# A change to a kernel

A Trainium2 kernel in raw Bass. Each change is traced through the code before it is run; then its result is given, and at the end why.

## The inputs

From the reference program:

~~~python
D_MODEL = 1024
BATCH = 1
SEQ = 512
DEPTH = 1
DEC_BATCH = 1
DEC_SEQ = 512
PAST_LEN = 128
GRID_W = 64
QBLK = 128
D_PLE = 256
EPS = 1e-6
H_A = 4
DH_A = 64
W_A = H_A * 2 * DH_A
H_B = 8
KV_B = 2
REP_B = H_B // KV_B
DH_B = 64
W_B = H_B * DH_B
ROPE_THETA = 10000.0
H_C = 8
DH_C = 64
W_C = H_C * DH_C
NA_ROWS = 8
NA_COLS = 16
T5_BUCKETS = 32
T5_MAX_DIST = 128
IN_SIZES = (
    2 * H_A * DH_A, 2 * H_A * DH_A, W_A, W_A,
    W_B, KV_B * DH_B, KV_B * DH_B, W_B,
    W_C, W_C, W_C, W_C,
    3 * D_MODEL,
)
IN_W = sum(IN_SIZES)
kernel_name = "hybrid_diff_gqa_natten_encoder"
_drawn_inputs = setup_inputs
def setup_inputs(seed: int = 0) -> dict:
    key = jax.random.key(seed)
    ks = jax.random.split(key, 20)
    f32 = jnp.float32
    def nrm(k, shape, scale):
        return jax.random.normal(k, shape, f32) * scale
    return {
        "x_prompt": nrm(ks[0], (BATCH, SEQ, D_MODEL), 1.0),
        "x_sample": nrm(ks[1], (DEC_BATCH, DEC_SEQ, D_MODEL), 1.0),
        "p_prompt": nrm(ks[2], (DEPTH, BATCH, SEQ, D_PLE), 1.0),
        "p_sample": nrm(ks[3], (DEPTH, DEC_BATCH, DEC_SEQ, D_PLE), 1.0),
        "t5_table": nrm(ks[4], (T5_BUCKETS, 2 * H_A), 0.2),
        "pre_norm_g": 1.0 + nrm(ks[5], (DEPTH, D_MODEL), 0.1),
        "w_in": nrm(ks[6], (DEPTH, D_MODEL, IN_W), D_MODEL ** -0.5),
        "lambda_qk": nrm(ks[7], (DEPTH, 4, DH_A), 0.1),
        "subln_g": 1.0 + nrm(ks[8], (DEPTH, 2 * DH_A), 0.1),
        "q_norm_g": 1.0 + nrm(ks[9], (DEPTH, DH_B), 0.1),
        "k_norm_g": 1.0 + nrm(ks[10], (DEPTH, DH_B), 0.1),
        "na_rpb": nrm(ks[11], (DEPTH, H_C, 2 * NA_ROWS - 1, 2 * NA_COLS - 1), 0.2),
        "w_branch_a": nrm(ks[12], (DEPTH, W_A, D_MODEL), W_A ** -0.5),
        "w_branch_b": nrm(ks[13], (DEPTH, W_B, D_MODEL), W_B ** -0.5),
        "w_branch_c": nrm(ks[14], (DEPTH, W_C, D_MODEL), W_C ** -0.5),
        "w_out": nrm(ks[15], (DEPTH, D_MODEL, D_MODEL), D_MODEL ** -0.5),
        "post_norm_g": 1.0 + nrm(ks[16], (DEPTH, D_MODEL), 0.1),
        "w_ple_proj": nrm(ks[17], (DEPTH, D_PLE, D_MODEL), D_PLE ** -0.5),
        "w_ple_gate": nrm(ks[18], (DEPTH, D_MODEL, D_MODEL), D_MODEL ** -0.5),
    }
def setup_inputs(seed=0):
    import zlib
    import numpy as np
    out = dict(_drawn_inputs(seed))
    spreads = {}
    factors = {'q_norm_g': 8.0, 'k_norm_g': 8.0, 'na_rpb': 3.795}
    for name, (base, spread) in spreads.items():
        noise = np.random.default_rng([zlib.crc32(name.encode()), seed]).standard_normal(out[name].shape)
        drawn = base * np.exp(spread * noise) if base else spread * noise
        out[name] = __import__('jax').numpy.asarray(drawn.astype(out[name].dtype))
    for name, factor in factors.items():
        out[name] = (out[name] * factor).astype(out[name].dtype)
    return out
~~~

## The kernel

This version passes the check below. Parts that the changes do not touch are left out, as marked.

~~~python
import concourse.bass as bass
from concourse import mybir
from contextlib import ExitStack
F32 = mybir.dt.float32
F32R = mybir.dt.float32r
ALU = mybir.AluOpType
ACT = mybir.ActivationFunctionType
AX = mybir.AxisListType
P = 128
D = 1024
KC = D // P
TOK = 1024
TILES = TOK // P
GROUPS = 2
SEQ = TOK // GROUPS
# ... lines 16 to 19 left out
HD = 64
UNITS = 4
D_PLE = 256
T5 = 32
REL = 2 * SEQ - 1
ZW = 16 * 6 + 64 * 7 + 16
WIN = (ROWS - 1) * GRID_W + 48
NBIAS = 7 * P
EPS = 1e-6
LAMBDA_INIT = 0.2
SCALE = HD ** -0.5
NEG = -3.0e38
LEAD = 8
# ... lines 33 to 45 left out
N_A = 0
# ... lines 47 to 58 left out
def build_program(nc, w_qkvg_a, w_qg_b, w_qkvg_c, w_gates, w_branch, w_out, w_pg, w_pe,
# ... lines 60 to 62 left out
    with ExitStack() as ctx:
        def sb(name, shape, dt=F32):
            return ctx.enter_context(nc.sbuf_tensor(name, shape, dt))
        def sem(name):
            return ctx.enter_context(nc.semaphore(name))
        h_hi = sb("h_hi", [P, KC, TOK], F32R)
        h_lo = sb("h_lo", [P, KC, TOK], F32R)
# ... lines 70 to 73 left out
        q_hi = sb("q_hi", [P, TOK], F32R)
        q_lo = sb("q_lo", [P, TOK], F32R)
        k_hi = sb("k_hi", [P, TOK], F32R)
        k_lo = sb("k_lo", [P, TOK], F32R)
        v_hi = sb("v_hi", [P, TILES, 3 * HD], F32R)
        v_lo = sb("v_lo", [P, TILES, 3 * HD], F32R)
        vg = sb("vg", [P, TOK])
# ... lines 81 to 83 left out
        tables = sb("tables", [P, 2 * NBIAS + ZW])
        stage = sb("stage", [P, 2, TOK])
        ident = sb("ident", [P, P])
# ... lines 87 to 90 left out
        ps = ctx.enter_context(nc.psum_tensor("ps", [P, 8, 512], F32))
        bias = tables[:, 0:2 * NBIAS].rearrange("p (e n) -> p e n", e=2)
        bias_a = [bias] + [m[:, 2 * i:2 * i + 2, :, :].rearrange("p t k q -> p (t k q)")[:, 0:2 * NBIAS]
                           .rearrange("p (e n) -> p e n", e=2) for i in range(1, UNITS)]
        raw = tables[:, 2 * NBIAS:]
        rope_tab = tables[:, 0:1280]
        rope_buf = tables[:, 1280:1280 + TOK]
        lambda_in = tables[:, 256:256 + 4 * HD]
        neg_half = small[:, 0:1]
        lam = small[:, 1:2]
        subg = small[:, 2:3]
        ones2 = small[:, 4:6]
        lam_sum = small[:, 6:8]
        lam_exp = small[:, 8:10]
        x_ss = small[:, 16:24]
        x_rstd = small[:, 24:32]
        a_ss = small[:, 32:64]
# ... lines 108 to 114 stand in the diff
        f_saved = sem("t5_bias_in_sbuf")
        f_stored = sem("t5_bias_in_dram")
        raw_in = sem("raw_bias_in")
        raw_used = sem("raw_bias_spread")
# ... lines 119 to 121 left out
        w_ready = sem("w_split")
        block_done = sem("block_done")
        half_done = sem("half_block_done")
        qa_hi_done = sem("a_q_hi_done")
        qa_ready = sem("a_q_split")
        ka_hi_done = sem("a_k_hi_done")
        ka_ready = sem("a_k_split")
        va_plain = sem("a_v_plain_saved")
        va_turned = sem("a_v_turned")
        va_hi_done = sem("a_v_hi_done")
        va_ready = sem("a_v_split")
        ga_tanh = sem("a_gate_tanh_done")
        ga_ready = sem("a_gate_ready")
        first_plain = sem("first_b_plain_saved")
# ... lines 136 to 142 stand in the diff
        h_hi_done = sem("h_hi_done")
        h_ready = sem("h_split")
        q_hi_done = sem("q_hi_done")
        q_ready = sem("q_split")
# ... lines 147 to 157 left out
        rope_turned = sem("rope_turned")
        rope_in = sem("rope_tables_in")
        v_zeroed = sem("v_zeroed")
        scores = sem("scores_done")
# ... lines 162 to 166 left out
        p_turned = sem("probs_turned")
        p0_turned = sem("probs_half0_turned")
# ... lines 169 to 172 left out
        mixed = sem("values_mixed")
# ... lines 174 to 198 left out
        out_w_split = sem("w_out_split")
        first_hi_done = sem("first_mt_hi_done")
        first_ready = sem("first_mt_split")
# ... lines 202 to 217 left out
        banks = lambda b: ps[:, b:b + 2, :].rearrange("p b n -> p (b n)")
        flat = lambda t: t[:, :, :].rearrange("p a n -> p (a n)")
        x_row = lambda t: m[:, t, :, :].rearrange("p k q -> p (k q)")
# ... lines 221 to 225 left out
        lhs = [(q_hi, q_lo), (k_hi, k_lo)]
        pg_parts = [(y_hi, y_lo), (h_hi[:, 0:4, :].rearrange("p a n -> p (a n)"),
                                   h_lo[:, 0:4, :].rearrange("p a n -> p (a n)"))]
        p_hi, p_lo = flat(v_hi), flat(v_lo)
        x2t = [(hi[:, :], lo[:, :]) for hi, lo in lhs] + [(h_hi[:, k, :], h_lo[:, k, :]) for k in range(4, KC)]
        p_raw = y[:, 2:4, :].rearrange("p a n -> p (a n)")
        o_tile = lambda c: y[:, c, 0:512]
        e_tile = lambda c: vg[:, c * 512:(c + 1) * 512]
# ... lines 234 to 239 stand in the diff
        ones_sq = x_row(1)[:, SEQ:SEQ + P]
        first_k, first_q, first_v = x_row(2), x_row(3), x_row(4)
        first_side = x_row(6)
        RAW_ROW = [2 * NBIAS + ZW, P]
# ... lines 244 to 292 left out
            def done(self, eng, instruction):
                instruction.then_inc(self.counter, 1)
                self.n += 1
                eng.wait_ge(self.counter, self.base + self.n)
# ... lines 297 to 304 left out
        def _(sp):
            def load_w(n, slot, src):
                sp.wait_ge(w_ready, LEAD + n - 1)
                sp.dma_start(stage[:, slot, 0:src.shape[-1]], src).then_inc(w_in_slot[slot], 16)
            def one(blocks, i):
                return blocks[bass.ds(i, 1)].rearrange("a p n -> (a p) n")
            def load_merge_start(b):
                for f in range(2):
                    load_w(N_MERGE[b] + f, (N_MERGE[b] + f) % 2, w_gates[b * KC + f])
            def load_merge_rest(b):
                n = N_MERGE[b]
                with sp.Fori(0, KC - 2) as f:
                    load_w(n + 2 + 2 * f, n % 2, one(w_branch, b * KC + f))
                    load_w(n + 3 + 2 * f, (n + 1) % 2, one(w_gates, b * KC + 2 + f))
                for f in range(2):
                    load_w(n + 14 + f, (n + f) % 2, w_branch[b * KC + 6 + f])
            def load_rope(gain, swapped):
                sp.dma_start(rope_tab[:, 0:512], rope_cos).then_inc(rope_in, 16)
# ... lines 323 to 341 stand in the diff
            for c in range(2):
                sp.sem_inc(o_stored[c], LEAD)
            def load_raw(i):
                for part in range(2):
# ... lines 346 to 349 left out
            for n in range(2, 4):
                load_w(N_A + n, n % 2, w_qkvg_a[N_A + n])
            for i in range(1, UNITS + 1):
                for k in range(2):
                    load_w(N_A + 4 * i + k, k, w_qkvg_a[4 * i + k])
# ... lines 355 to 372 left out
            def load_raw_c(i):
                sp.wait_ge(rope_turned, LEAD + UNITS + 1)
# ... lines 375 to 399 left out
            sp.wait_ge(out_w_split, LEAD + EARLY)
            sp.dma_start(vg[:, :], post_g.broadcast_to([P, D])).then_inc(g_in, 16)
            for c in range(2):
                sp.dma_start(y[:, c, :], x_tok[c]).then_inc(xr_in[c], 16)
# ... lines 404 to 406 left out
            with sp.Fori(1, TILES // 2) as i:
                for c in range(2):
                    load_w(N_PG[0] + 2 * i + c, c, one(w_pg, 2 * i + c))
                    sp.wait_ge(x2_ready, LEAD + 2 * i + c - 1)
                    sp.dma_start(y[:, c, :], one(x_tok, 2 * i + c)).then_inc(xr_in[c], 16)
# ... lines 412 to 419 left out
            for e in range(len(EMBEDS)):
                if 1 <= e < KC // 2:
                    for c in range(2):
                        load_w(N_PG[1] + 2 * e + c, c, w_pg[KC + 2 * e + c])
# ... lines 424 to 427 left out
        def _(pool):
            steps = Steps(pool_step)
            def inv_sqrt(dst, src, signal):
                n = src.shape[-1]
                nc.gpsimd.tensor_tensor(dst, src, neg_half.broadcast_to([P, n]), ALU.pow).then_inc(signal, 1)
# ... lines 433 to 441 stand in the diff
                hi = w_hi[:, slot, 0:width] if hi is None else hi
                nc.gpsimd.tensor_tensor(dst, stage[:, slot, 0:width], f32(hi), ALU.subtract).then_inc(w_ready, 1)
            def split_merge(b, chunks):
                n, slot = N_MERGE[b], N_MERGE[b] % 2
                with pool.Fori(chunks.start, chunks.stop) as f:
                    split_w(n + 3 + 2 * f, 1 - slot)
                    split_w(n + 4 + 2 * f, slot, width=512)
            def spread_bias(i):
                if i == 1:
                    pool.wait_ge(x_turned, LEAD + TILES)
# ... lines 452 to 458 left out
                    pool.wait_ge(raw_used, LEAD + 2 * i + part + 1)
                pool.sem_inc(bias_ready, 1)
            def y_rstd(c):
# ... lines 462 to 468 stand in the diff
            for i in range(UNITS):
                n = N_A + 4 * i + 4
                split_w(n, 0)
# ... lines 472 to 480 left out
            inv_sqrt(head_rstd, head_ss, head_pow)
            pool.wait_ge(mixed, LEAD + 2 * UNITS)
            nc.gpsimd.memset(f32(v_hi[:, :, HD:2 * HD]), 0.0)
            nc.gpsimd.memset(f32(v_lo[:, :, HD:2 * HD]), 0.0).then_inc(v_zeroed, 1)
            y_rstd(2 * UNITS - 1)
            def finish_rope(n, side):
# ... lines 487 to 493 left out
                nc.gpsimd.tensor_tensor(heads, heads, rstd, ALU.mult).then_inc(roped, 1)
# ... lines 495 to 556 left out
            def out_tile(i, c, last):
                cols = bass.ds((2 * i + c) * 512, 512)
                split_w(N_PG[0] + 2 * i + c, c, dst=y_lo[:, cols], width=512, hi=y_hi[:, cols])
                if last:
                    for k in range(2):
                        split_w(N_PE + k, k, dst=w_lo[:, k, :])
                pool.wait_ge(r_var, LEAD + 2 * i + c + 1)
                inv_sqrt(x_rstd[:, c:c + 1], x_ss[:, c:c + 1], r_pow)
# ... lines 565 to 569 left out
            for k in range(KC):
                cols = slice(k * 512, (k + 1) * 512)
                split_w(N_PG[1] + k, k % 2, dst=pg_parts[1][1][:, cols], width=512, hi=pg_parts[1][0][:, cols])
        @block.tensor
# ... lines 574 to 580 stand in the diff
            pe.sem_inc(block_done, LEAD + N_MERGE[0])
            def project_part(slot, bank, k, first, last):
                for part, (w, h) in enumerate([(w_hi, h_hi), (w_hi, h_lo), (w_lo, h_hi)]):
                    for g in range(GROUPS):
                        done = mm(ps[:, bank + g, :], w[:, slot, k * P:(k + 1) * P],
                                  h[:, k, g * SEQ:(g + 1) * SEQ],
                                  start=first and part == 0, stop=last and part == 2)
                return done
            def project(n, slot, bank, chunks=range(KC)):
                if 0 in chunks:
                    pe.wait_ge(w_ready, LEAD + n + 1)
                for k in chunks:
                    done = project_part(slot, bank, k, k == 0, k == KC - 1)
# ... lines 594 to 603 left out
            def turn(src, bank, signal):
                for t in range(TILES):
                    done = nc.tensor.transpose(banks(bank)[:, t * P:(t + 1) * P], src[:, t * P:(t + 1) * P],
                                               ident[:, :])
                done.then_inc(signal, 1)
            def score(t):
# ... lines 610 to 616 left out
                done.then_inc(scores, 1)
# ... lines 618 to 622 left out
            def mix(g):
# ... lines 624 to 628 left out
                done.then_inc(mixed, 1)
# ... lines 630 to 792 left out
            def start_half_c(T, name, unit, g):
# ... lines 794 to 807 left out
                if g == 0:
                    pe.wait_ge(w_ready, LEAD + n + 1)
            def project_pieces(T, pieces):
                for name, unit, g, bank, k in pieces:
# ... lines 812 to 817 left out
                    if k == KC - 1:
                        done.then_inc(half_done, 1)
# ... lines 820 to 837 left out
            def merge_branch(b, f, n, slot):
# ... lines 839 to 844 left out
                pe.wait_ge(w_ready, LEAD + n + 1)
                for c in range(UNITS):
                    if isinstance(f, int) and f == 0:
                        pe.wait_ge(y_split, LEAD + UNITS * b + c + 1)
                    for part, (w, yy) in enumerate([(w_hi, y_hi), (w_hi, y_lo), (w_lo, y_hi)]):
                        for g in range(GROUPS):
                            done = mm(ps[:, branch_bank(f) + g, :], w[:, slot, c * P:(c + 1) * P],
# ... lines 852 to 854 left out
            def merge_rest(b):
# ... lines 856 to 859 left out
                with pe.Fori(1, KC // 2 - 1) as j:
                    for c in range(2):
                        f = 2 * j + c
                        merge_branch(b, f, n + 2 + 4 * j + 2 * c, slot)
# ... lines 864 to 898 stand in the diff
            for T in range(TILES_A):
                if T % 2 == 0 and T + 2 < TILES_A:
                    score_pair(T + 2)
                half_step(T, between_a)
# ... lines 903 to 905 left out
            turn(first_v, 6, turned)
# ... lines 907 to 909 left out
            turn(rope_buf, 2, rope_turned)
# ... lines 911 to 1054 left out
        def _(act):
# ... lines 1056 to 1064 left out
            def split_w(n, slot, uses, dst=None, width=TOK, free=False):
                act.wait_ge(w_in_slot[slot], 16 * uses)
                if dst is None:
                    if not free:
                        act.wait_ge(block_done, LEAD + n - 1)
                    dst = w_hi[:, slot, 0:width]
                nc.scalar.copy(dst, stage[:, slot, 0:width]).then_inc(w_hi_done, 1)
# ... lines 1072 to 1114 left out
            def exp_a(T):
                act.wait_ge(maxed, LEAD + T + 1)
                for e in range(2):
                    probs = s[:, T % 2, e, :]
                    done = nc.scalar.activation(probs, probs, ACT.Exp, bias=stat[:, T % 2, 2 + e:3 + e],
                                                accum_out=stat[:, T % 2, 4 + e:5 + e])
# ... lines 1121 to 1141 left out
            def half_out(T):
                name, unit, g = half_of(T)
                c = 2 * unit + g
                cols = slice(g * SEQ, (g + 1) * SEQ)
                src = ps[:, half_bank(T), :]
                act.wait_ge(half_done, LEAD + 5 + T)
                if name in ("q", "k"):
                    act.wait_ge(scores, LEAD + QT * (c - 1))
                    dst, scale, signal = (q_hi, SCALE, qa_hi_done) if name == "q" else (k_hi, 1.0, ka_hi_done)
# ... lines 1151 to 1157 left out
                else:
                    dst = {"bk": first_k, "bq": first_q, "bv": first_v}[name]
# ... lines 1160 to 1181 left out
            def exp_c(T):
                lo, hi = C_KEYS[T % QT]
                act.wait_ge(maxed, LEAD + BEFORE_C + T + 1)
                for e in range(2):
                    probs = s[:, T % 2, e, 0:(hi - lo) * P]
                    done = nc.scalar.activation(probs, probs, ACT.Exp, bias=stat[:, T % 2, 2 + e:3 + e],
                                                accum_out=stat[:, T % 2, 4 + e:5 + e])
# ... lines 1189 to 1206 left out
            def half_out_c(T):
                name, unit, g = half_of_c(T)
                a, c = LEAD + 2 * UNITS, 2 * unit + g
                cols = slice(g * SEQ, (g + 1) * SEQ)
                src = ps[:, half_bank(T), :]
# ... lines 1212 to 1214 left out
                if name in ("q", "k"):
                    act.wait_ge(scores, LEAD + BEFORE_C + QT * (c - 1))
                    dst, scale, signal = (q_hi, SCALE, qa_hi_done) if name == "q" else (k_hi, 1.0, ka_hi_done)
# ... lines 1218 to 1221 left out
                else:
                    act.wait_ge(y_ready, LEAD + 4 * UNITS + max(c - 1, 0))
                    nc.scalar.activation(vg[:, cols], src, ACT.Tanh, scale=0.5).then_inc(ga_tanh, 1)
            def m0_out(g):
                act.wait_ge(half_done, LEAD + HALVES_A + 5 + TILES_C - 6 + g)
                act.wait_ge(va_turned, LEAD + 4 * UNITS)
# ... lines 1228 to 1230 left out
            def split_c(n):
                i, k = divmod(n - N_C, 4)
                before = LEAD + HALVES_A
                if n == N_MERGE[2] + 2:
                    act.wait_ge(half_done, before + 5 + TILES_C - 6 + 1)
                else:
                    act.wait_ge(half_done, before + n - N_C - 1 if n < N_C + 4 else before + 5 + 8 * i - [8, 7, 4, 3][k])
# ... lines 1238 to 1255 left out
            def split_y(b, c):
# ... lines 1257 to 1260 left out
                act.wait_ge(mixed, LEAD + 8 * (b + 1))
                nc.scalar.copy(y_hi[:, c * TOK:(c + 1) * TOK], y[:, c, :]).then_inc(y_hi_done, 1)
            def merge_tanh(b, f, n, c):
                act.wait_ge(block_done, LEAD + n + 1)
                act.wait_ge(merged, LEAD + b * KC + f - 1)
                nc.scalar.activation(s_row(c), banks(4 + 2 * c), ACT.Tanh, scale=0.5).then_inc(mg_tanh, 1)
            def merge(b):
# ... lines 1268 to 1274 left out
                for c in range(2):
                    chunk(0, c)
                with act.Fori(1, KC // 2 - 1) as j:
                    for c in range(2):
# ... lines 1279 to 1312 stand in the diff
            values_hi_a(-2)
            scale_a(0)
            exp_a(1)
            scale_a(1)
# ... lines 1317 to 1326 left out
            act.wait_ge(rope_turned, LEAD + 1)
# ... lines 1328 to 1333 left out
            act.wait_ge(rope_turned, LEAD + 2)
            q_to_hi(UNITS, 0)
            def attend_b(i, last):
                u = UNITS + i
                n, uses = N_B + 2 * i, N_B // 2 + 2 + i
                for t in range(8):
# ... lines 1340 to 1343 left out
                    if t == 3 and not last:
                        act.wait_ge(rope_turned, LEAD + 2 + i)
# ... lines 1346 to 1359 left out
                if not last:
                    act.wait_ge(rope_turned, LEAD + 3 + i)
# ... lines 1362 to 1412 left out
            def out_tile(i, c, last):
# ... lines 1414 to 1417 left out
                split_w(N_PG[0] + 2 * i + c, c, N_PG[0] // 2 + i + 1,
                        dst=y_hi[:, bass.ds((2 * i + c) * 512, 512)], width=512)
# ... lines 1420 to 1427 left out
            def turned_hi(t):
# ... lines 1429 to 1431 left out
                if t >= KEPT:
                    act.wait_ge(pe_done, LEAD + EMBEDS.index((slot, 1)) + 1)
# ... lines 1434 to 1437 left out
            def embed(e):
# ... lines 1439 to 1441 left out
                if e < KC // 2:
                    for k in range(2):
                        split_w(N_PG[1] + 2 * e + k, k, N_PG[1] // 2 + e + 1,
                                dst=pg_parts[1][0][:, (2 * e + k) * 512:(2 * e + k + 1) * 512], width=512)
                act.wait_ge(pe_done, LEAD + e + 1)
                act.wait_ge(o_ready, LEAD + max(e - 1, 0))
                nc.scalar.activation(e_tile(c), ps[:, c, :], ACT.Tanh, scale=0.5).then_inc(e_tanh, 1)
# ... lines 1449 to 1455 left out
        @block.vector
        def _(dve):
            steps = Steps(dve_step)
            sub = lambda out, whole, hi: nc.vector.tensor_tensor(out, whole, f32(hi), ALU.subtract)
# ... lines 1460 to 1466 stand in the diff
                           diag_ready, y_normed, y_split, merged, mt_ready, r_var, x2_ready, x2_split,
                           p_split, o_ready, dve_step):
                dve.sem_inc(signal, LEAD)
            def mean_square(ss, n, signal):
                nc.vector.tensor_scalar(ss, ss, 1.0 / n, EPS, ALU.mult, ALU.add).then_inc(signal, 1)
            def find_max(u, t):
                dve.wait_ge(scores, LEAD + 8 * u + t + 1)
# ... lines 1474 to 1479 left out
            def norm_probs(u, t):
                p0 = s[:, t % 2, 0, :]
                dve.wait_ge(scales_ready, LEAD + 8 * u + t + 1)
                nc.vector.tensor_scalar(p0, p0, stat[:, t % 2, 6:7], None, ALU.mult).then_inc(normed, 1)
            def probs_lo(u, j):
                for e in range(2):
                    dve.wait_ge(pt0_hi_done if e == 0 else pt_hi_done, half_count(u, j + 1, e, True))
                    dst, src = turned_probs(pt_lo, j, e)
                    sub(dst, src, turned_probs(pt_hi, j, e)[0]).then_inc(pt0_ready if e == 0 else pt_ready, 1)
# ... lines 1489 to 1492 left out
            def take_y(u, i, g):
                dve.wait_ge(mixed, LEAD + 2 * u + g + 1)
                dve.wait_ge(gate_ready, LEAD + u + 1)
                stt(out=y_row(i)[:, g * SEQ:(g + 1) * SEQ], in0=ps[:, 2 + g, :], scalar=0.5,
                    in1=vg[:, g * SEQ:(g + 1) * SEQ], op0=ALU.mult, op1=ALU.mult).then_inc(y_ready, 1)
# ... lines 1498 to 1504 left out
            def q_to_lo(u, bank):
                dve.wait_ge(q_hi_done, LEAD + u + 1)
                stt(out=q_lo[:, :], in0=banks(bank), scalar=SCALE, in1=f32(q_hi[:, :]), op0=ALU.mult,
                    op1=ALU.subtract).then_inc(q_ready, 1)
            def k_to_lo(k_count, bank):
                dve.wait_ge(k_hi_done, LEAD + k_count + 1)
                sub(k_lo[:, :], banks(bank), k_hi[:, :]).then_inc(k_ready, 1)
            def max_a(T):
# ... lines 1513 to 1515 left out
                dve.wait_ge(scores, LEAD + T + 1)
                dve.wait_ge(p_turned, LEAD + max(T - 1, 0))
# ... lines 1518 to 1520 left out
                for e in range(2):
                    done = nc.vector.tensor_tensor_reduce(
                        out=s[:, T % 2, e, :], in0=ps[:, 2 + 2 * (T % 2) + e, :],
                        in1=bias_a[i][:, e, first:first + SEQ], scale=1.0, scalar=NEG, op0=ALU.add, op1=ALU.max,
                        accum_out=st[:, e:e + 1])
# ... lines 1526 to 1537 left out
            def probs_lo_a(T):
                dve.wait_ge(pt_hi_done, LEAD + T + 1)
                dst, src = turned_a(pt_lo, T)
# ... lines 1541 to 1547 left out
            def half_lo(T):
                name, unit, g = half_of(T)
                c = 2 * unit + g
                cols = slice(g * SEQ, (g + 1) * SEQ)
                src = ps[:, half_bank(T), :]
# ... lines 1553 to 1563 left out
            def take_y_a(c):
                i, g = divmod(c, GROUPS)
                cols = slice(g * SEQ, (g + 1) * SEQ)
# ... lines 1567 to 1609 left out
            def split_y(b, c):
                dve.wait_ge(y_hi_done, LEAD + b * UNITS + c + 1)
                sub(y_lo[:, c * TOK:(c + 1) * TOK], y[:, c, :], y_hi[:, c * TOK:(c + 1) * TOK]).then_inc(y_split, 1)
            def merge_add(b, f, n, c):
                gate_row = s_row(c)
                dve.wait_ge(mg_tanh, LEAD + b * KC + f + 1)
                if b == 2 and isinstance(f, int) and f == 0:
                    dve.wait_ge(m0_tanh, LEAD + GROUPS)
# ... lines 1618 to 1622 left out
                if b == 0:
                    stt(out=m_f, in0=by_tile(gate_row), scalar=1.0, in1=by_tile(product), op0=ALU.add,
                        op1=ALU.mult).then_inc(merged, 1)
                else:
                    steps.done(dve, stt(out=gate_row, in0=gate_row, scalar=1.0, in1=product, op0=ALU.add,
                                        op1=ALU.mult))
                    nc.vector.tensor_tensor(m_f, m_f, by_tile(gate_row), ALU.add).then_inc(merged, 1)
            def merge(b, between=None, before_6=None, before_7=None):
# ... lines 1631 to 1637 left out
                with dve.Fori(1, KC // 2 - 1) as j:
                    steps.loop(j - 1, 0 if b == 0 else 2)
                    for c in range(2):
                        chunk(j, c)
                steps.leave(KC // 2 - 2)
                if before_6:
                    before_6()
                merge_add(b, 6, n + 14, 0)
# ... lines 1646 to 1652 stand in the diff
            steps.done(dve, nc.vector.tensor_tensor(prod, rows[:, :, 0, :], rows[:, :, 1, :], ALU.mult))
            nc.vector.tensor_reduce(lam_sum, prod, AX.X, ALU.add).then_inc(lam_summed, 1)
            steps.done(dve, nc.vector.tensor_scalar(subg, subg, 1.0 - LAMBDA_INIT, None, ALU.mult))
# ... lines 1656 to 1691 stand in the diff
            values_lo_a(-2)
            combine(0)
            scales_a(1)
            combine(1)
            for T in range(TILES_A - 2):
                step_a(T)
            def max_c(T):
# ... lines 1699 to 1701 left out
                if t in (0, 1, 3):
                    dve.wait_ge(bias_ready, LEAD + UNITS + 3 * i + [0, 1, 3].index(t) + 1)
                dve.wait_ge(scores, LEAD + BEFORE_C + T + 1)
                dve.wait_ge(p_turned, LEAD + BEFORE_C + T - 1)
                dve.sem_inc(dve_entered, 1)
                st = stat[:, T % 2, :]
                for e in range(2):
                    done = nc.vector.tensor_tensor_reduce(
                        out=s[:, T % 2, e, 0:width], in0=ps[:, 2 + 2 * (T % 2) + e, 0:width],
                        in1=bias[:, e, first:first + width], scale=1.0, scalar=NEG, op0=ALU.add, op1=ALU.max,
                        accum_out=st[:, e:e + 1])
                steps.done(dve, done)
                nc.vector.tensor_scalar(st[:, 2:4], st[:, 0:2], -1.0, None, ALU.mult).then_inc(maxed, 1)
# ... lines 1715 to 1717 left out
            def norm_c(T):
# ... lines 1719 to 1721 left out
                nc.vector.tensor_scalar(p0, p0, stat[:, T % 2, 6:7], None, ALU.mult).then_inc(normed, 1)
            def probs_lo_c(T, e):
                dve.wait_ge(*[(pt0_hi_done, LEAD + BEFORE_C - TILES_C + T + 1), (pt_hi_done, LEAD + BEFORE_C + T + 1)][e])
                dst, src = turned_c(pt_lo, T, e)
                sub(dst, src, turned_c(pt_hi, T, e)[0]).then_inc(pt0_ready if e == 0 else pt_ready, 1)
# ... lines 1727 to 1732 left out
            def half_lo_c(T):
                name, unit, g = half_of_c(T)
                c = 2 * UNITS + 2 * unit + g
                cols = slice(g * SEQ, (g + 1) * SEQ)
                src = ps[:, half_bank(T), :]
                if name == "q":
                    dve.wait_ge(qa_hi_done, LEAD + c + 1)
                    stt(out=q_lo[:, cols], in0=src, scalar=SCALE, in1=f32(q_hi[:, cols]), op0=ALU.mult,
                        op1=ALU.subtract).then_inc(qa_ready, 1)
                elif name == "k":
                    dve.wait_ge(ka_hi_done, LEAD + c + 1)
                    sub(k_lo[:, cols], src, k_hi[:, cols]).then_inc(ka_ready, 1)
# ... lines 1745 to 1748 left out
            def take_y_c(c):
                i, g = divmod(c, GROUPS)
                cols = slice(g * SEQ, (g + 1) * SEQ)
# ... lines 1752 to 1880 left out
            def first_lo():
                out_w_lo(range(4, EARLY))
                dve.wait_ge(first_hi_done, LEAD + 1)
                stt(out=lhs[0][1][:, 0:FIRST], in0=x_row(0)[:, 0:FIRST], scalar=0.5,
                    in1=f32(lhs[0][0][:, 0:FIRST]), op0=ALU.mult, op1=ALU.subtract).then_inc(first_ready, 1)
# ... lines 1886 to 1908 left out
            def turned_lo(t):
# ... lines 1910 to 1913 left out
                cols = slice(slot * 256, (slot + 1) * 256)
# ... lines 1915 to 1944 left out
def kernel(**inputs):
# ... lines 1946 to 1989 left out
    data = dict(
        w_qkvg_a=np.concatenate([zipped(aq, ak, av, ag), blocks(bk, P), queries_b[0:1], blocks(bv, P)]),
# ... lines 1992 to 2000 left out
        x_tok=tokens(f["x_prompt"], f["x_sample"]),
        p_feat=np.ascontiguousarray(p_tok.reshape(TILES, P, 2, P).transpose(3, 0, 2, 1).reshape(P, -1)),
        t5_table=f["t5_table"], t5_onehot=onehot,
        lambda_rows=f["lambda_qk"].reshape(1, 4 * HD),
        pre_g=f["pre_norm_g"].reshape(1, D), post_g=f["post_norm_g"].reshape(1, D),
# ... lines 2006 to 2021 left out
~~~

## The check

Each version is built for the chip and then run in the instruction-level simulator with its race detector on. The run must end, and the outputs must be finite and agree with the reference within bounds. A version can fail by a data race, a semaphore race, a deadlock, NaN or inf, wrong values, a read of memory that it has not written, or a refusal by the build. The simulator fills memory that was never written with NaN and refuses most reads of bytes that still belong to an earlier tile.

## Change 1, to the kernel above

~~~diff
--- before.py
+++ after.py
@@ -108,7 +108,11 @@
         a_rstd = small[:, 64:96]
         head_ss, head_rstd = small[:, 96:112], small[:, 112:128]
         const_in = sem("const_in")
-        x_in = [sem(f"x_in{i}") for i in range(4)]
+        gain_in = sem("pre_gain_in")
+        ident_loaded = sem("ident_in")
+        t5_in = sem("t5_table_in")
+        first_half = sem("first_halves_done")
+        x_in = [sem(f"x_in{i}") for i in range(TILES)]
         lam_summed = sem("lambda_summed")
         lam_exped = sem("lambda_exp")
         f_turned = sem("t5_bias_in_psum")
@@ -136,7 +140,6 @@
         pt_zeroed = sem("pt_corner_zeroed")
         m0_tanh = sem("first_merge_gate_tanh")
         x_sq = sem("x_squared")
-        x_var = sem("x_variance")
         x_pow = sem("x_rstd_ready")
         x_scaled = sem("x_scaled")
         x_turned = sem("x_turned")
@@ -234,6 +237,7 @@
         out_early = [y[:, k, :] for k in range(UNITS)] + [vg[:, :], rope_buf]
         FIRST = (KC - 1) * P
         X_BANKS = [2, 6, 0]
+        FIRST_BANKS = {("q", 0): 4, ("k", 0): 5, ("q", 1): 0, ("k", 1): 1}
         y_squares = x_row(0)[:, 0:SEQ]
         diagonal = x_row(0)[:, SEQ:2 * SEQ]
         v_plain = x_row(1)[:, 0:SEQ]
@@ -323,19 +327,25 @@
                 sp.dma_start(rope_tab[:, 512:1024], rope_sin).then_inc(rope_in, 16)
                 sp.dma_start(rope_tab[:, 1024:1152], gain.broadcast_to([P, P])).then_inc(rope_in, 16)
                 sp.dma_start(rope_tab[:, 1152:1280], swapped.broadcast_to([P, P])).then_inc(rope_in, 16)
-            sp.dma_start(ident[:, :], ident_in).then_inc(const_in, 16)
-            sp.dma_start(vg[:, :], pre_g.broadcast_to([P, D])).then_inc(const_in, 16)
-            sp.dma_start(tables[0:T5, 0:8], t5_table).then_inc(const_in, 16)
-            sp.dma_start(y[0:T5, 1, :], t5_onehot).then_inc(const_in, 16)
+            def load_x(t):
+                sp.dma_start(x_row(t), x_tok[t]).then_inc(x_in[t], 16)
+            for t in range(2):
+                load_x(t)
+            sp.dma_start(vg[:, :], pre_g.broadcast_to([P, D])).then_inc(gain_in, 16)
+            sp.dma_start(ident[:, :], ident_in).then_inc(ident_loaded, 16)
+            for t in range(2, 4):
+                load_x(t)
+            sp.dma_start(tables[0:T5, 0:8], t5_table).then_inc(t5_in, 16)
+            sp.dma_start(y[0:T5, 1, :], t5_onehot).then_inc(t5_in, 16)
+            load_w(N_A, 0, w_qkvg_a[0])
+            for t in range(4, 6):
+                load_x(t)
+            load_w(N_A + 1, 1, w_qkvg_a[1])
+            for t in range(6, TILES):
+                load_x(t)
             sp.dma_start(subg, subln_g).then_inc(const_in, 16)
             sp.dma_start(lambda_in, lambda_rows.broadcast_to([P, 4 * HD])).then_inc(const_in, 16)
             sp.dma_start(mask[:, :, :], c_mask).then_inc(const_in, 16)
-            for c in range(4):
-                if c == 3:
-                    load_w(N_A, 0, w_qkvg_a[0])
-                sp.dma_start(m[:, 2 * c:2 * c + 2, :, :].rearrange("p t k q -> p t (k q)"),
-                             x_tok[2 * c:2 * c + 2].rearrange("t p d -> p t d")).then_inc(x_in[c], 16)
-            load_w(N_A + 1, 1, w_qkvg_a[1])
             sp.wait_ge(f_saved, LEAD + 1)
             sp.dma_start(f_scratch, y[0:8, 0, :]).then_inc(f_stored, 16)
             sp.wait_ge(f_stored, 16)
@@ -433,9 +443,12 @@
             for signal in (raw_used, bias_ready, x_pow, head_pow, roped, y_pow, r_pow, v_zeroed, w_ready, pool_step):
                 pool.sem_inc(signal, LEAD)
             steps.done(pool, nc.gpsimd.memset(neg_half, -0.5))
-            for c in range(TILES // 2):
-                pool.wait_ge(x_var, LEAD + c + 1)
-                inv_sqrt(x_rstd[:, 2 * c:2 * c + 2], x_ss[:, 2 * c:2 * c + 2], x_pow)
+            def x_inv_sqrt(t):
+                pool.wait_ge(x_sq, LEAD + t + 1)
+                steps.done(pool, nc.gpsimd.tensor_scalar(x_ss[:, t:t + 1], x_ss[:, t:t + 1], EPS, None, ALU.add))
+                inv_sqrt(x_rstd[:, t:t + 1], x_ss[:, t:t + 1], x_pow)
+            for t in range(4):
+                x_inv_sqrt(t)
             def split_w(n, slot, dst=None, width=TOK, hi=None):
                 pool.wait_ge(w_hi_done, LEAD + n + 1)
                 dst = w_lo[:, slot, 0:width] if dst is None else dst
@@ -462,7 +475,11 @@
                 pool.wait_ge(a_var, LEAD + c + 1)
                 inv_sqrt(a_rstd[:, 4 * c:4 * c + 4], a_ss[:, 4 * c:4 * c + 4], y_pow)
             split_w(N_A, 0)
+            for t in range(4, 6):
+                x_inv_sqrt(t)
             split_w(N_A + 1, 1)
+            for t in range(6, TILES):
+                x_inv_sqrt(t)
             spread_bias(0)
             for k in range(2, 4):
                 split_w(N_A + k, k % 2)
@@ -574,7 +591,7 @@
         def _(pe):
             mm = nc.tensor.matmul
             last = UNITS - 1
-            for signal in (f_turned, x_turned, half_done, va_turned, rope_turned, scores, p_turned, p0_turned, mixed,
+            for signal in (f_turned, x_turned, first_half, half_done, va_turned, rope_turned, scores, p_turned, p0_turned, mixed,
                            ss_done, spread, r_done, x2_turned, pe_done):
                 pe.sem_inc(signal, LEAD)
             pe.sem_inc(turned, LEAD + UNITS)
@@ -864,35 +881,45 @@
                         merge_gate(b, f + 2, n + 3 + 4 * j + 2 * c, 1 - slot, c)
                 merge_branch(b, 6, n + 14, slot)
                 merge_branch(b, 7, n + 15, 1 - slot)
-            def first_product(g, chunks):
+            def first_product(name, g, chunks):
+                slot = "qk".index(name)
+                bank = FIRST_BANKS[name, g]
                 if 0 in chunks:
-                    pe.wait_ge(w_ready, LEAD + N_A + 1)
+                    pe.wait_ge(w_ready, LEAD + N_A + slot + 1)
                     pe.wait_ge(h_ready, LEAD + (g + 1) * QT)
                 for k in chunks:
                     for part, (w, h) in enumerate([(w_hi, h_hi), (w_hi, h_lo), (w_lo, h_hi)]):
-                        done = mm(ps[:, 4 + g, :], w[:, 0, k * P:(k + 1) * P], h[:, k, g * SEQ:(g + 1) * SEQ],
+                        done = mm(ps[:, bank, :], w[:, slot, k * P:(k + 1) * P], h[:, k, g * SEQ:(g + 1) * SEQ],
                                   start=k == 0 and part == 0, stop=k == KC - 1 and part == 2)
-                return done
-            pe.wait_ge(const_in, 16 * 7)
+                if KC - 1 in chunks:
+                    done.then_inc(first_half if g == 0 else half_done, 1)
+            def turn_x(t):
+                pe.wait_ge(x_scaled, LEAD + t + 1)
+                if t >= 3:
+                    pe.wait_ge(h_ready, LEAD + t - 2)
+                if t == 4:
+                    pe.wait_ge(f_saved, LEAD + 1)
+                turn(x_row(t), X_BANKS[t % 3], x_turned)
+            pe.wait_ge(ident_loaded, 16)
+            for t in range(4):
+                turn_x(t)
+            pe.wait_ge(t5_in, 32)
+            pe.wait_ge(h_ready, LEAD + 2)
             for c in range(2):
-                done = mm(ps[0:8, c, :], tables[0:T5, 0:8], y[0:T5, 1, c * 512:(c + 1) * 512],
+                done = mm(ps[0:8, X_BANKS[1] + c, :], tables[0:T5, 0:8], y[0:T5, 1, c * 512:(c + 1) * 512],
                           start=True, stop=True)
             done.then_inc(f_turned, 1)
-            for t in range(TILES):
-                pe.wait_ge(x_scaled, LEAD + t + 1)
-                if t == 2:
-                    pe.wait_ge(f_saved, LEAD + 1)
-                if t >= 3:
-                    pe.wait_ge(h_ready, LEAD + t - 2)
-                turn(x_row(t), X_BANKS[t % 3], x_turned)
-                if t >= 4:
-                    first_product(0, range(2 * t - 8, 2 * t - 6))
-            pe.wait_ge(h_ready, LEAD + TILES)
-            first_product(1, range(KC)).then_inc(half_done, 1)
-            pe.wait_ge(w_ready, LEAD + N_A + 2)
-            for k in range(KC):
-                done = project_part(1, 2, k, k == 0, k == KC - 1)
-            done.then_inc(half_done, 1)
+            first_product("q", 0, range(2))
+            turn_x(4)
+            first_product("q", 0, range(2, 5))
+            turn_x(5)
+            first_product("q", 0, range(5, KC))
+            turn_x(6)
+            first_product("k", 0, range(4))
+            turn_x(7)
+            first_product("k", 0, range(4, KC))
+            first_product("q", 1, range(KC))
+            first_product("k", 1, range(KC))
             half_step(-2, lambda T: None)
             score_pair(0)
             half_step(-1, between_a)
@@ -1279,34 +1306,45 @@
                         chunk(j, c)
                 split_w(n + 15, 1 - slot, uses(15), width=512)
                 merge_tanh(b, 7, n + 13, 1)
-            act.wait_ge(f_turned, LEAD + 1)
-            nc.scalar.copy(y[0:8, 0, :], ps[0:8, 0:2, :].rearrange("p b n -> p (b n)")).then_inc(f_saved, 1)
-            act.wait_ge(lam_summed, LEAD + 1)
-            nc.scalar.activation(lam_exp, lam_sum, ACT.Exp).then_inc(lam_exped, 1)
             def square_x(t):
-                act.wait_ge(x_in[t // 2], 16)
+                act.wait_ge(x_in[t], 16)
                 act.wait_ge(x_sq, LEAD + t - 1)
-                nc.scalar.activation(y[:, 2 + t % 2, :], x_row(t), ACT.Square, accum_out=x_ss[:, t:t + 1]) \
-                    .then_inc(x_sq, 1)
-            for t in range(5):
-                square_x(t)
-            for t in range(TILES):
-                if t + 5 < TILES:
-                    square_x(t + 5)
-                if t == 3:
-                    split_w(0, 0, 1)
+                nc.scalar.activation(y[:, 2 + t % 2, :], x_row(t), ACT.Square, scale=D ** -0.5,
+                                     accum_out=x_ss[:, t:t + 1]).then_inc(x_sq, 1)
+            def h_hi_part(t):
                 act.wait_ge(x_turned, LEAD + t + 1)
                 nc.scalar.copy(h_hi[:, :, t * P:(t + 1) * P],
                                banks(X_BANKS[t % 3]).rearrange("p (k q) -> p k q", k=KC)).then_inc(h_hi_done, 1)
+            def first_hi(name, g):
+                act.wait_ge(first_half if g == 0 else half_done, LEAD + 1 + "qk".index(name))
+                dst, signal = (q_hi, qa_hi_done) if name == "q" else (k_hi, ka_hi_done)
+                nc.scalar.activation(dst[:, g * SEQ:(g + 1) * SEQ], ps[:, FIRST_BANKS[name, g], :], ACT.Copy,
+                                     scale=SCALE if name == "q" else 1.0).then_inc(signal, 1)
+            for t in range(4):
+                square_x(t)
+            h_hi_part(0)
+            h_hi_part(1)
+            split_w(0, 0, 1)
+            h_hi_part(2)
+            square_x(4)
+            h_hi_part(3)
+            square_x(5)
             split_w(N_A + 1, 1, 1)
-            act.wait_ge(half_done, LEAD + 1)
-            for g in range(GROUPS):
-                nc.scalar.activation(q_hi[:, g * SEQ:(g + 1) * SEQ], ps[:, 4 + g, :], ACT.Copy, scale=SCALE) \
-                    .then_inc(qa_hi_done, 1)
+            square_x(6)
+            act.wait_ge(f_turned, LEAD + 1)
+            nc.scalar.copy(y[0:8, 0, :], ps[0:8, X_BANKS[1]:X_BANKS[1] + 2, :].rearrange("p b n -> p (b n)")) \
+                .then_inc(f_saved, 1)
+            square_x(7)
+            for t in range(4, TILES):
+                h_hi_part(t)
+                if t == 6:
+                    first_hi("q", 0)
+            act.wait_ge(lam_summed, LEAD + 1)
+            nc.scalar.activation(lam_exp, lam_sum, ACT.Exp).then_inc(lam_exped, 1)
+            first_hi("k", 0)
+            first_hi("q", 1)
             split_a(N_A + 2)
-            act.wait_ge(half_done, LEAD + 2)
-            for g in range(GROUPS):
-                nc.scalar.copy(k_hi[:, g * SEQ:(g + 1) * SEQ], ps[:, 2 + g, :]).then_inc(ka_hi_done, 1)
+            first_hi("k", 1)
             split_a(N_A + 3)
             half_out(-2)
             exp_a(0)
@@ -1460,7 +1498,7 @@
             stt = nc.vector.scalar_tensor_tensor
             for signal in (q_ready, k_ready, v_ready, gate_ready):
                 dve.sem_inc(signal, LEAD + UNITS)
-            for signal in (lam_summed, x_var, x_scaled, h_ready, out_w_split, first_ready,
+            for signal in (lam_summed, x_scaled, h_ready, out_w_split, first_ready,
                            qa_ready, ka_ready, va_ready, ga_ready,
                            head_var, rotated, maxed, scales_ready, normed, pt_ready, pt0_ready,
                            y_ready, ss_saved, a_var,
@@ -1646,7 +1684,38 @@
                 if before_7:
                     before_7()
                 merge_add(b, 7, n + 15, 1)
-            dve.wait_ge(const_in, 16 * 7)
+            def h_scale(t):
+                dve.wait_ge(x_pow, LEAD + t + 1)
+                stt(out=x_row(t), in0=x_row(t), scalar=x_rstd[:, t:t + 1], in1=vg[:, :], op0=ALU.mult,
+                    op1=ALU.mult).then_inc(x_scaled, 1)
+            def h_lo_part(t):
+                dve.wait_ge(h_hi_done, LEAD + t + 1)
+                sub(h_lo[:, :, t * P:(t + 1) * P], banks(X_BANKS[t % 3]).rearrange("p (k q) -> p k q", k=KC),
+                    h_hi[:, :, t * P:(t + 1) * P]).then_inc(h_ready, 1)
+            def first_lo(name, g):
+                src, cols = ps[:, FIRST_BANKS[name, g], :], slice(g * SEQ, (g + 1) * SEQ)
+                if name == "q":
+                    dve.wait_ge(qa_hi_done, LEAD + g + 1)
+                    stt(out=q_lo[:, cols], in0=src, scalar=SCALE, in1=f32(q_hi[:, cols]), op0=ALU.mult,
+                        op1=ALU.subtract).then_inc(qa_ready, 1)
+                else:
+                    dve.wait_ge(ka_hi_done, LEAD + g + 1)
+                    sub(k_lo[:, cols], src, k_hi[:, cols]).then_inc(ka_ready, 1)
+            dve.wait_ge(gain_in, 16)
+            for t in range(3):
+                h_scale(t)
+            h_lo_part(0)
+            h_scale(3)
+            for t in range(1, 4):
+                h_lo_part(t)
+            for t in range(4, 7):
+                h_scale(t)
+            h_lo_part(4)
+            h_scale(7)
+            for t in range(5, TILES):
+                h_lo_part(t)
+            first_lo("q", 0)
+            dve.wait_ge(const_in, 16 * 3)
             steps.done(dve, nc.vector.memset(ones2, 1.0))
             rows = lambda_in.rearrange("p (a b d) -> p a b d", a=2, b=2)
             prod = s[:, 0, 0, 0:2 * HD].rearrange("p (a d) -> p a d", a=2)
@@ -1656,36 +1725,12 @@
             dve.wait_ge(lam_exped, LEAD + 1)
             steps.done(dve, nc.vector.tensor_tensor(lam, lam_exp[:, 0:1], lam_exp[:, 1:2], ALU.subtract))
             steps.done(dve, nc.vector.tensor_scalar(lam, lam, LAMBDA_INIT, None, ALU.add))
-            def h_lo_part(t):
-                dve.wait_ge(h_hi_done, LEAD + t + 1)
-                sub(h_lo[:, :, t * P:(t + 1) * P], banks(X_BANKS[t % 3]).rearrange("p (k q) -> p k q", k=KC),
-                    h_hi[:, :, t * P:(t + 1) * P]).then_inc(h_ready, 1)
-            def mean_square_x(c):
-                dve.wait_ge(x_sq, LEAD + 2 * c + 2)
-                mean_square(x_ss[:, 2 * c:2 * c + 2], D, x_var)
-            mean_square_x(0)
-            for c in range(TILES // 2):
-                dve.wait_ge(x_pow, LEAD + c + 1)
-                for t in range(2 * c, 2 * c + 2):
-                    stt(out=x_row(t), in0=x_row(t), scalar=x_rstd[:, t:t + 1], in1=vg[:, :], op0=ALU.mult,
-                        op1=ALU.mult).then_inc(x_scaled, 1)
-                if c + 1 < TILES // 2:
-                    mean_square_x(c + 1)
-                if c >= 1:
-                    h_lo_part(2 * c - 2)
-                    h_lo_part(2 * c - 1)
-            h_lo_part(TILES - 2)
-            h_lo_part(TILES - 1)
             dve.wait_ge(f_stored, 16)
             dve.wait_ge(x_turned, LEAD + 2)
             nc.vector.memset(ones_sq, 1.0)
-            for g in range(GROUPS):
-                dve.wait_ge(qa_hi_done, LEAD + g + 1)
-                stt(out=q_lo[:, g * SEQ:(g + 1) * SEQ], in0=ps[:, 4 + g, :], scalar=SCALE,
-                    in1=f32(q_hi[:, g * SEQ:(g + 1) * SEQ]), op0=ALU.mult, op1=ALU.subtract).then_inc(qa_ready, 1)
-            for g in range(GROUPS):
-                dve.wait_ge(ka_hi_done, LEAD + g + 1)
-                sub(k_lo[:, g * SEQ:(g + 1) * SEQ], ps[:, 2 + g, :], k_hi[:, g * SEQ:(g + 1) * SEQ]).then_inc(ka_ready, 1)
+            first_lo("k", 0)
+            first_lo("q", 1)
+            first_lo("k", 1)
             max_a(0)
             max_a(1)
             scales_a(0)
~~~

### Trace

1. Hunks in order.
- Semaphores: `gain_in`, `ident_loaded`, `t5_in`, `first_half` are added; `x_in` grows from 4 to 8; `x_var` is removed.
- `FIRST_BANKS`: q0 in bank 4, k0 in 5, q1 in 0, k1 in 1. `X_BANKS` stays [2, 6, 0], two banks each.
- SP: x loads go per tile, constants are reordered, and `const_in` now totals 48.
- Pool: `x_inv_sqrt(t)` per tile, interleaved with `split_w(N_A)` and `split_w(N_A + 1)`.
- PE: `first_product(name, g, chunks)`, `turn_x`, and the T5 matmul moved to banks 6 and 7.
- ACT: squares, `h_hi_part`, `first_hi` reordered. DVE: `h_scale`, `h_lo_part`, `first_lo` reordered, lambda work moved later.

2. SP order. `load_w(N_A, 0, ...)` waits for `w_ready >= LEAD - 1` (N_A = 0), and `load_w(N_A + 1, 1)` for `w_ready >= LEAD`. Pool's opening `sem_inc(signal, LEAD)` meets both, so every x load is issued without waiting on a split. Slots 0 and 1 of `stage` are distinct.

3. Do the loads overlap? `tables[0:T5, 0:8]` is columns 0 to 7 and `lambda_in` is columns 256 to 511. `y[0:T5, 1, :]` is row 1, while squares write `y[:, 2 + t % 2, :]`, rows 2 and 3. F is saved into `y[0:8, 0, :]`. All are disjoint. `x_row(t)` is m[:, t], one row per load, with its own semaphore of 16. `t5_in` gets 32 from two DMAs and is waited on at 32, the full total; `const_in` likewise gets 3 × 16 and is waited on at 48.

4. Square. ACT computes Square(x · D^-0.5) with `accum_out=x_ss[:, t:t+1]`, giving sum(x²)/D. Pool adds EPS, then `inv_sqrt` raises it to `neg_half`. The result is (mean + EPS)^-0.5, as before. `x_sq` starts at LEAD where? It was used before as `act.wait_ge(x_sq, LEAD + t - 1)`, its ACT start list being in omitted lines. Pool waits for LEAD + t + 1, fired by square t. Square t first waits for square t-2, so can increment t+1 come from anyone else? ACT completions are in order, since its queue is strict FIFO. Pool's tensor_scalar operates on SBUF, legal there; `steps.done` waits before the pow.

5. Does `x_rstd` or `x_ss` meet `a_ss`? small[:, 16:24] and [24:32] against [32:64]: disjoint.

6. Pool order against ACT. Pool: x0..3, split 0, x4, x5, split 1, x6, x7. ACT: squares 0–3, h_hi 0, h_hi 1, split_w 0, h_hi 2, sq4, h_hi 3, sq5, split_w 1, sq6, f copy, sq7, h_hi 4..7. Pool's `split_w(0)` needs `w_hi_done` LEAD + 1 after h_hi 1, which needs x_turned 2, hence x_pow 2: already done. x4 needs sq4, after h_hi 2, needing turn 2. Pool split 1 needs ACT split 1, after sq5. x6 needs sq6. No cycle here.

7. PE order: turn 0, 1, 2, 3, T5, q0[0:2], turn 4, q0[2:5], turn 5, q0[5:8], turn 6, k0[0:4], turn 7, k0[4:8], q1, k1. turn 3 waits for h_ready LEAD + 1 (h_lo 0), bank pair 2,3 reuse. DVE: scale 0,1,2, lo 0, scale 3, lo 1,2,3, scale 4,5,6, lo 4, scale 7, lo 5,6,7. T5 waits for h_ready LEAD + 2, so tile 1's banks 6,7 have been read by both ACT (h_hi 1 precedes h_lo 1) and DVE. turn 4 goes to banks 6,7 and waits for h_ready LEAD + 2 and `f_saved` LEAD + 1. ACT's f copy reads banks 6:8 and increments `f_saved`. That closes the reuse.

8. Does q0 deadlock before turn 4? It waits for w_ready LEAD + 1 and h_ready LEAD + 4. h_lo 3 needs h_hi 3, needing x_turned 4: done earlier on PE. w_ready LEAD + 1 is Pool's split 0. ACT's path to f copy needs f_turned (PE, before q0) and split_w 1, sq6. Sq6 waits only for x_in[6] and x_sq. DVE scale 4 needs x_pow 5, which needs Pool x4: fine. DVE scale 6 is needed before lo 4; x6 needs Pool split 1 and sq6, neither depending on lo 4. h_hi 4 needs turn 4, which needs scale 4, f_saved and q0[0:2]. Scale 7 comes after lo 4, needing h_hi 4; fine. turn 5 needs h_ready LEAD + 3 (banks 0,1), turn 6 LEAD + 4 (banks 2,3), turn 7 LEAD + 5 (banks 6,7, lo 4). No cycle.

9. Does the PE's q0 in bank 4 clash? X banks use 0–3 and 6,7; bank 4 is free, bank 5 takes k0. q1 goes to bank 0 and k1 to bank 1, last used by turn 5 (t % 3 = 2). q1 waits for h_ready LEAD + 8, so lo 5 has ended, and h_hi 5 too. k0's wait: w_ready LEAD + 2 and h_ready LEAD + 4. Pool split 1 depends on ACT split 1, ahead of f copy; fine.

10. `w_ready` as a counter: Pool increments split 0 and split 1; `load_w(2)` needs LEAD + 1 and `load_w(3)` needs LEAD + 2. ACT's split 2 writes w_hi slot 0 while q products read it. `split_a(N_A + 2)` is called after `first_hi("q", 1)`, which waits for half_done LEAD + 1, meaning q1 done. Its slot is free. `split_a(N_A + 3)` follows `first_hi("k", 1)`, waiting for half_done LEAD + 2, k1 done. Pool's lo write follows `w_hi_done` for each. Stage slots are closed by `w_ready`.

11. Counts. `first_half` gets q0 → LEAD + 1, k0 → LEAD + 2; `half_done` gets q1, k1 → LEAD + 2 total, the same two as before. `qa_hi_done`: q0, q1; `ka_hi_done`: k0, k1; in order on ACT. ACT order q0, k0, q1, k1 matches DVE `first_lo` q0, k0, q1, k1. ACT's q0 is after h_hi 6, needs q0[5:8], issued before turn 6: fine. DVE's q0 follows lo 7.

12. Lambda. ACT waits for `lam_summed` after h_hi 7 and first_hi q0; DVE does first_lo q0, const_in 48, then sums, increments. Then DVE waits for `lam_exped`, from ACT right after. k0 follows on ACT without needing DVE. `prod = s[:, 0, 0, 0:2 * HD]` is free until max_a. `lambda_in` columns 256–511 lie inside `tables`, where `raw` and `bias` live: can SP's T5 bias load overwrite them before DVE reads? Formerly DVE read lambda at the start, and ACT's f copy preceded the lambda exp, with f_saved not waiting for it. Now `f_saved` comes long before the lambda read. The left-out SP lines 346 to 349 load raw/bias tiles after `f_stored`. `bias` of unit 0 is `tables[:, 0:1792]`, including columns 256–511.

13. Who writes `bias_a[0]`? Printed Pool lines show `spread_bias(0)` after x7; for i == 1 it waits for `x_turned` LEAD + TILES since m is overwritten. For i = 0, raw is at `tables[:, 1792:]`, and Pool's spread writes columns 0–1791. Pool's spread 0 comes after x_inv_sqrt(7) and split 1, while DVE's `tensor_tensor(prod, rows...)` comes after lo 7 and first_lo q0. Which wait orders them? Before, Pool's spread came after `split_w(N_A + 1)`, whose ACT half followed h_hi 7 and, at the head of ACT, `lam_summed`; that chain ordered the lambda read before the spread.

14. Trace that chain now. ACT's split_w(1) follows sq5 and precedes the `lam_summed` wait. Pool's x7 needs sq7, also ahead of `lam_summed`. So neither Pool wait comes after DVE's read. The remaining candidate is `raw_in`, a load from `f_scratch` gated by `f_stored`; `f_saved` also precedes the lambda wait on ACT. Only lines 452 to 458 could hold another wait, and they are left out. `raw_used` and `bias_ready` do not relate to lambda in printed use.

15. Likewise T5's table in columns 0–7: PE reads it before `f_turned`, before f_saved, so the raw chain closes that. The lambda DMA itself: SP issues it before the `f_saved` wait, but no completion wait for `const_in` precedes the raw load or Pool's spread. So both the DMA write and DVE's read of `tables[:, 256:512]` are unordered with Pool's spread of unit 0.

16. `ones_sq` in x_row(1)[:, 512:640] waits for `x_turned` LEAD + 2, closed. `x_row(0)` used as `y_squares` and `diagonal` and `x_row(1)` used as `v_plain` come later. `vg` gain read by scale 7 precedes later gate writes through h_ready.

17. Forecast. Waits form no cycle, and PSUM reuse is closed. The fault met first is the lambda rows in `tables[:, 256:512]`, which Pool's unit-0 bias spread writes with no printed ordering after `lam_summed`. The race detector is expected to report it on every schedule; the residual doubt is the omitted spread lines.

Verdict before the run: it fails with a data race (chance of passing: 30 in 100).

### Result

The version failed with a data race.

~~~text
RaceCondition: Single-core race (core 0)
WRITE(tables) without proper synchronization with prior op WRITE(tables) that updates const_in to 32, but this WRITE only waited on const_in >= 0. The prior op is SDMA packets on HWDGE queue of SP (qSPDynamicHW) engines 0,1,2,3,4,5,6,7,8,9,10,11,12,13,14,15 (#15 on engine 0).
Prior Instruction I-69 :  SP DMACopy out=[dt.float32@tables_set+256:[[2352, 128], [1, 256]]] in=[dt.float32@in_lambda_rows_set:[[0, 128], [1, 256]]] queue=qSPDynamicHW mode=Copy oob_is_err=True cce_op=AluOpType.bypass single_packet=False ant_dge_precooked=True  update:S[const_in]+=16
Current Instruction I-493 :  PL TensorCopy out=[dt.float32@tables_set:[[2352, 128], [1, 896]]] in=[dt.float32@tables_set+2351:[[2352, 128], [-16, 7], [-64, 8], [-1, 16]]]  update:S[raw_bias_spread]++1
~~~

## Why change 1 failed

Another version passed the same check. Against the failing version:

~~~diff
--- before.py
+++ after.py
@@ -95,7 +95,7 @@
         raw = tables[:, 2 * NBIAS:]
         rope_tab = tables[:, 0:1280]
         rope_buf = tables[:, 1280:1280 + TOK]
-        lambda_in = tables[:, 256:256 + 4 * HD]
+        lambda_in = s[:, 1, 0, 0:4 * HD]
         neg_half = small[:, 0:1]
         lam = small[:, 1:2]
         subg = small[:, 2:3]
~~~

`lambda_in = tables[:, 256:256 + 4 * HD]` is columns 256 to 511. I-69 is the DMA of `lambda_rows` into it, and I-493 is a Pool copy that writes columns 0 to 895 of `tables`, the unit-0 bias. The two writes overlap, and Pool "only waited on const_in >= 0".

Before the change, `pe.wait_ge(const_in, 16 * 7)` stood ahead of the T5 matmul. The path `f_turned`, `f_saved`, `f_stored` and the raw load therefore began after every constant had landed. A second chain ran from DVE's wait on `const_in` through `lam_summed` and ACT's `split_w(N_A + 1, 1, 1)` to Pool; the change breaks it too, since that split now precedes ACT's wait on `lam_summed`. PE now waits only for `ident_loaded` and `t5_in`. The one printed wait left is DVE's `dve.wait_ge(const_in, 16 * 3)` after `first_lo("q", 0)`, and nothing printed carries it to Pool's spread. The message confirms the gap. The rule is that a chain of waits from the earlier DMA's full count orders an access behind it. The Trainium skill's DMA page makes the completion semaphore that order.

The repair's `lambda_in = s[:, 1, 0, 0:4 * HD]` cures the race by removing the overlap. `prod` lies in `s[:, 0, 0, 0:2 * HD]`, apart from the rows, and the next printed writer of `s[:, 1, 0, :]` is `max_a(1)`, later on DVE behind the `const_in` wait.

A chip could be harmed: a late DMA can overwrite bias, or Pool can overwrite lambda rows before DVE reads them. Not run.

The trace in hindsight. The forecast was right. Steps 12 to 15 decided it, and step 15 names the reported write pair: the lambda DMA against Pool's spread. Step 13 traces the old order through `lam_summed` only. That chain is real, but the removed PE wait on `const_in` at 112 was a second protection and goes unnamed.

Step 14 is false in "Only lines 452 to 458 could hold another wait": the left-out body of `load_raw`, 346 to 349, could hold one too. Steps 12 to 14 rest on those unseen lines; the message settles that no wait there covers `const_in`. The second pair named, DVE's read of the lambda rows against Pool's write, is likely real but not reported. The passing version lacks it, since the rows no longer lie in `tables`.

To carry over. When a shared constants semaphore is split or its early wait moved, list every buffer its DMAs fill and each later writer of the same bytes on other engines. For each, find the chain of waits that still starts at the DMA's full count.
